# A change to a kernel

A Trainium2 kernel in Tile. Each change is traced through the code before it is run; then its result is given, and at the end why.

## The inputs

From the reference program:

~~~python
D_MODEL = 1024
BATCH = 1
SEQ = 256
DEPTH = 2
CTX_LEN = 256
GRID_W = 64
N_MIXERS = 4
N_SUB = 3
N_MOD = 3 * N_SUB
D_FF = 2816
RMS_EPS = 1e-6
NEG_INF = -1e30
ROPE_BASE = 10000.0
S5_GROUP = 16
S5_GROUPS = D_MODEL // S5_GROUP
S5_STATE = 64
S5_DT_MIN = 1e-3
S5_DT_MAX = 1e-1
DIFF_HEAD_DIM = 64
DIFF_HEADS = D_MODEL // (2 * DIFF_HEAD_DIM)
Q_BLOCK = 128
NA_HEADS = 16
NA_HEAD_DIM = D_MODEL // NA_HEADS
WIN_H = 8
WIN_W = 16
HG_EXPAND = 128
HG_HEADS = D_MODEL // HG_EXPAND
HG_CHUNK = 64
kernel_name = "hybrid_s5_diffattn_natten_hgrn2_macaron_dit"
f32 = jnp.float32
~~~

The reference program's inputs, by name, type and shape:

~~~text
x: float32 [1, 256, 1024]
c: float32 [1, 1024]
ctx: float32 [1, 256, 1024]
c_ctx: float32 [1024]
w_ada: float32 [2, 1024, 9216]
b_ada: float32 [2, 9216]
g_pre: float32 [2, 3, 1024]
g_post: float32 [2, 3, 1024]
w_ff1: float32 [2, 2, 1024, 2816]
w_ff3: float32 [2, 2, 1024, 2816]
w_ff2: float32 [2, 2, 2816, 1024]
s5_a_re: float32 [1, 2, 64, 64]
s5_a_im: float32 [1, 2, 64, 64]
s5_log_dt: float32 [1, 2, 64]
s5_b_re: float32 [1, 2, 64, 64, 16]
s5_b_im: float32 [1, 2, 64, 64, 16]
s5_c_re: float32 [1, 2, 64, 16, 64]
s5_c_im: float32 [1, 2, 64, 16, 64]
s5_d: float32 [1, 1024]
s5_w_glu: float32 [1, 1024, 1024]
s5_b_glu: float32 [1, 1024]
da_w_qkv: float32 [1, 1024, 3072]
da_w_o: float32 [1, 1024, 1024]
da_lam_q1: float32 [1, 64]
da_lam_k1: float32 [1, 64]
da_lam_q2: float32 [1, 64]
da_lam_k2: float32 [1, 64]
da_subln: float32 [1, 128]
na_w_qkv: float32 [0, 1024, 3072]
na_w_o: float32 [0, 1024, 1024]
na_rpb: float32 [0, 16, 15, 31]
hg_w_qig: float32 [0, 1024, 3072]
hg_w_f: float32 [0, 2, 1024, 1024]
hg_b_f: float32 [0, 2, 1024]
hg_lb_logits: float32 [2, 1024]
hg_gnorm: float32 [0, 128]
hg_w_o: float32 [0, 1024, 1024]
~~~

## The kernel

This version passes the check below. Parts that the changes do not touch are left out, as marked.

~~~python
import math
from contextlib import ExitStack, contextmanager
import numpy as np
import concourse.bass as bass
import concourse.tile as tile
from concourse import mybir
F32 = mybir.dt.float32
F32R = mybir.dt.float32r
I32 = mybir.dt.int32
AF = mybir.ActivationFunctionType
ALU = mybir.AluOpType
PSUM = bass.MemoryType.PSUM
AX = mybir.AxisListType
D = 1024
# ... lines 15 to 21 stand in the diff
    def __init__(self, tc, a, es):
        self.tc, self.nc, self.a, self.es = tc, tc.nc, a, es
        self.pools()
        self.consts()
    def pool(self, name, bufs, **kw):
        return self.es.enter_context(self.tc.tile_pool(name=name, bufs=bufs, **kw))
    def pools(self):
        p = self.pool("per", 1)
        self.per = p
        self.x = p.tile([128, 2, ND, H], F32, name="x")
        self.y = p.tile([128, 2, ND, H], F32, name="y")
        self.hb_p = self.pool("hbp", 1)
# ... lines 34 to 40 stand in the diff
    def new_hb(self):
        self.hb = self.hb_p.tile([128, 2, 2, ND, H], F32R, name="hb", tag="hb")
    def consts(self):
        nc, p, a = self.nc, self.per, self.a
        w = a["cst"].shape[1]
        self.cst = p.tile([128, w], F32, name="cst")
        nc.sync.dma_start(self.cst, a["cst"])
        c = self.cst
        self.eye = c[:, 0:128]
        self.neye = c[:, 128:256]
        self.ones = c[:, 256:384]
        self.sel1 = c[:, 384:385]
        self.sel2 = c[:, 386:388]
        self.vec = p.tile([128, a["vec"].shape[1]], F32, name="vec")
        nc.sync.dma_start(self.vec, a["vec"])
        v = self.vec
# ... lines 57 to 62 stand in the diff
        ck = self.nrm_p.tile([128, ND, 2], F32, name="ck")
        nc.sync.dma_start(ck, self.a["cvk"])
        nc.gpsimd.memset(self.sk, 0.0)
# ... lines 66 to 72 stand in the diff
        nc = self.nc
        for nb in range(2):
            po = bank()
            for kh in range(2):
                st = self.stage_p.tile([128, 4, 512], F32, name="stg")
                nc.sync.dma_start(st, self.a["wada0"][nb0 + nb, kh].rearrange("p (k n) -> p k n", k=4))
                for j in range(4):
                    nc.tensor.matmul(po[32 * j:32 * j + 32, :], self.sk[:, 4 * kh + j, :], st[:, j, :],
                                     start=(kh == 0), stop=(kh == 1))
            ev = tmp()
            nc.scalar.activation(out=ev, in_=po, func=AF.Copy)
            pt = self.ps_st.tile([128, 4, 2], F32, name="st")
            for q in range(4):
                nc.tensor.matmul(pt[:, q, :], ev[:, 128 * q:128 * q + 128], self.sel2, start=True, stop=True)
            nc.scalar.activation(out=self.mod[:, l, s, k, 4 * nb:4 * nb + 4, :], in_=pt, func=AF.Copy)
    def mod_job(self, l, s, k, d, after=None):
# ... lines 89 to 92 left out
        w = self.ada_p.tile([128, D], F32, name="wad")
        nc.sync.dma_start(w, self.a["wadat"][((l * 3 + s) * 3 + k) * ND + d - 16])
        for h in range(2):
            if l == 1 and s == 2 and h == 0:
                continue
            jk = self.ada_p.tile([128, D], mybir.dt.bfloat16, name="wjk", bufs=1)
            nc.vector.tensor_tensor_reduce(out=jk, in0=w, in1=self.sb[:, h, :], op0=ALU.mult, op1=ALU.add,
                                           scale=1.0, scalar=0.0, accum_out=self.mod[:, l, s, k, d, h:h + 1])
    def mod_fin(self, l, s, kinds, hs=(0, 1)):
        nc = self.nc
        for k in kinds:
            for h in hs:
                m = self.mod[:, l, s, k, :, h]
                nc.vector.tensor_tensor(out=m, in0=m, in1=self.bada[:, l, s, k, :], op=ALU.add)
                if k == 1:
                    nc.vector.scalar_tensor_tensor(out=m, in0=m, scalar=1.0, in1=self.gpre[:, l, s, :],
                                                   op0=ALU.add, op1=ALU.mult)
                if k == 2:
                    nc.vector.scalar_tensor_tensor(out=m, in0=m, scalar=(1.0 if s == 1 else 0.5),
                                                   in1=self.gpost[:, l, s, :], op0=ALU.mult, op1=ALU.mult)
    def stat_begin(self):
        return self.ps_st.tile([128, H], F32, name="st")
    def stat_add(self, part, k, src):
        nc = self.nc
        sq = self.sq_p.tile([128, H], F32, name="sq")
        nc.scalar.activation(out=sq if len(src.shape) == 2 else sq.rearrange("p (t c) -> p t c", t=8), in_=src, func=AF.Square)
        j = k % 4
        nc.tensor.matmul(part[32 * j:32 * j + 32, :], self.ones[:, 0:32], sq, start=(k < 4), stop=(k >= 4))
# ... lines 121 to 140 left out
    def stat_end(self, part):
        nc = self.nc
        sb = self.nrm_p.tile([128, H], F32, name="sb_")
        nc.vector.tensor_copy(sb, part)
        cm = self.ps_st.tile([128, 2], F32, name="st")
        for t in range(2):
            nc.tensor.matmul(cm[:, t:t + 1], sb[:, 128 * t:128 * t + 128], self.sel1, start=True, stop=True)
# ... lines 148 to 154 left out
        bc = self.ps_st.tile([128, H], F32, name="st")
# ... lines 156 to 165 left out
    def post(self, l, s, h, part, mixed=False):
        nc = self.nc
        bc = self.stat_end(part).rearrange("p (t c) -> p t c", t=8)
# ... lines 169 to 177 left out
    def pre(self, l, s, h, split=True, mixed=False):
        nc = self.nc
        part = self.stat_begin()
        for k in range(ND):
            self.stat_add(part, k, self.x[:, h, k])
        bc = self.stat_end(part)
# ... lines 184 to 195 left out
    def split(self, hi, lo, src):
        self.act_last = self.nc.scalar.activation(out=hi, in_=src, func=AF.Copy)
        self.last = self.nc.vector.tensor_tensor(out=lo, in0=src, in1=hi, op=ALU.subtract)
    def wload(self, src, n, widths, eng=None):
        nc = self.nc
        st = self.stage_p.tile([128, n], F32, name="stg")
        (eng or nc.sync).dma_start(st, src)
        out, o = [], 0
        for w in widths:
            hi = self.w_p.tile([128, w], F32R, name="wh")
            lo = self.w_p.tile([128, w], F32R, name="wl")
            self.split(hi, lo, st[:, o:o + w])
# ... lines 208 to 211 left out
    @contextmanager
    def behind(self):
        with self.tc.issue_after(self.conv[0]), self.tc.issue_after(self.conv[1]):
            yield
    def wseq(self, items):
        q = []
        for it in items:
            q.append(self.wload(*it))
            if len(q) == 2:
                yield q.pop(0)
        yield q.pop(0)
    def mm3(self, out, w, rhs, first, last):
        nc = self.nc
        (wh, wl), (xh, xl) = w, rhs
        nc.tensor.matmul(out, wh, xh, start=first, stop=False)
        nc.tensor.matmul(out, wh, xl, start=False, stop=False)
        nc.tensor.matmul(out, wl, xh, start=False, stop=last)
    def ffn(self, l, s, hs, jobs=lambda es: []):
        nc, a = self.nc, self.a
        fi = 2 * l + (s // 2)
        nh = len(hs)
        N = H * nh
        both = nh == 2
        hsl = slice(0, 2) if both else hs[0]
        gch = {}
        def hk(k, h=None):
# ... lines 238 to 244 stand in the diff
            acc = es.enter_context(self.tc.tile_pool(name="acc", bufs=2, space=PSUM))
            if l == 0 and s == 0:
                for k in range(2):
                    self.mod_pe(2 * k, 0, 0, k, lambda: mm.tile([128, 512], F32, name="mm"),
                                lambda: sp.tile([128, 512], F32, name="gf"))
# ... lines 250 to 262 stand in the diff
                pend, f = [], 0
                for p, nf in enumerate(PARTS):
                    for i in range(nf):
                        yield a["w13"][fi, f], 2048, (1024, 1024)
# ... lines 267 to 276 stand in the diff
                st = next(wq)
                return [(w[0].rearrange("p (k m) -> p k m", k=ND), w[1].rearrange("p (k m) -> p k m", k=ND))
                        for w in st]
            def mms1(ps, ws, h=None):
                for z, w in zip(ps, ws):
                    o = z if h is None else z[:, h, :]
                    for k in range(ND):
                        self.mm3(o, (w[0][:, k], w[1][:, k]), hk(k, h), k == 0, k == ND - 1)
            def act1(f, ps):
                z1, z3 = ps
# ... lines 287 to 289 left out
                nc.vector.tensor_tensor(out=gf, in0=si, in1=z3, op=ALU.mult)
                gh = gp.tile([128, nh, H], F32R, name="gh")
                gl = gp.tile([128, nh, H], F32R, name="gl")
                self.split(gh, gl, gf)
                gch[f] = (gh, gl)
            def psz():
                return [mm.tile([128, nh, H], F32, name="mm") for _ in range(2)]
# ... lines 297 to 316 stand in the diff
                            o = acc.tile([128, nh, H], F32, name="acc")
                        for i in range(nf):
                            g = gch[f0 + i]
                            if last:
                                g = tuple(t[:, hs.index(h)] for t in g)
                            self.mm3(o, (w[d][0][:, i], w[d][1][:, i]), g, i == 0, i == nf - 1)
                        if last:
# ... lines 324 to 326 left out
                        else:
# ... lines 328 to 330 left out
                            if first:
                                nc.scalar.activation(out=yd, in_=o, func=AF.Copy)
                            else:
                                nc.vector.tensor_tensor(out=yd, in0=yd, in1=o, op=ALU.add)
                    if last:
                        yield h, parts[h]
            f = 0
            pend = None
            first2 = []
            if both:
                first2 = [(load1(0), psz()), (load1(1), psz())]
                for h in hs:
                    for k in range(ND):
                        for ws, ps in first2:
                            for z, w in zip(ps, ws):
                                self.mm3(z[:, h], (w[0][:, k], w[1][:, k]), hk(k, h), k == 0, k == ND - 1)
            for p, nf in enumerate(PARTS):
                f0 = f
                for _ in range(nf):
                    if f < len(first2):
                        ps = first2[f][1]
                    else:
                        ws, ps = load1(f), psz()
                        mms1(ps, ws)
                    with self.behind():
                        act1(f, ps)
                    while jobs and done < total * (f + 1) / NFF:
                        w, job = jobs.pop(0)
                        done += w
                        job()
                    if pend:
                        for _ in ff2(*pend):
                            pass
                        pend = None
                    f += 1
                pend = (p, f0, nf, p == len(PARTS) - 1)
            for h, part in ff2(*pend):
                yield h, part
# ... lines 369 to 433 left out
    def s5_alloc(self, es):
# ... lines 435 to 439 left out
        self.l8 = self.per.tile([128, 2, 2, 64], F32, name="l8")
        p = es.enter_context(self.tc.tile_pool(name="s5p", bufs=1))
# ... lines 442 to 444 left out
    def s5_powers(self):
        with self.tc.tile_pool(name="s5a", bufs=1) as p:
            yield from self.s5_powers_(p, self.q0, self.pc, self.pq)
    def s5_powers_(self, p, q0, pc, pq):
# ... lines 449 to 451 left out
        are, aim, ldt = in_[:, 0], in_[:, 1], in_[:, 2]
        tt = p.tile([128, 8, 64], F32, name="tt")
        t = [tt[:, i] for i in range(8)]
        P = p.tile([128, 2, 9, 64], F32, name="P")
# ... lines 456 to 459 left out
        yield
        nc.vector.tensor_tensor(out=dt, in0=aim, in1=dt, op=ALU.mult)
        self.sincos(t[4], t[6], dt, t[:4])
        yield
# ... lines 464 to 467 left out
        for n in (1, 2, 4):
            src = [P[:, c, 1:1 + n] for c in range(2)]
            fac = [P[:, c, n].unsqueeze(1).to_broadcast([128, n, 64]) for c in range(2)]
            self.cmul(P[:, 0, n + 1:2 * n + 1], P[:, 1, n + 1:2 * n + 1], *src, *fac, tt[:, 0:n], tt[:, 4:4 + n])
# ... lines 472 to 475 left out
        yield
# ... lines 477 to 490 left out
        for c in range(2):
            nc.scalar.activation(out=pc[0:64, c], in_=P[0:64, c, 0:8], func=AF.Copy)
            nc.scalar.activation(out=Q[64:128, c], in_=P[64:128, c, 1:9], func=AF.Copy)
            for k in range(8):
                nc.scalar.activation(out=pc[64:128, c, k], in_=P[64:128, c, 7 - k], func=AF.Copy)
                nc.scalar.activation(out=Q[0:64, c, k], in_=P[0:64, c, 8 - k], func=AF.Copy)
        yield
# ... lines 498 to 500 left out
        yield
    def s5_out_maps(self, es):
        nc, a, q0, pc, kb = self.nc, self.a, self.q0, self.pc, self.kb
        p = es.enter_context(self.tc.tile_pool(name="s5c", bufs=2))
        bd = [p.tile([128, 2, 2, 32], F32, name=f"bd{i}", bufs=1) for i in range(2)]
# ... lines 506 to 508 left out
        for q in range(4):
            kk = p.tile([128, 4, 128], F32, name="kk", bufs=1)
            for b in range(4 * q, 4 * q + 4):
                po = self.ps_st.tile([128, 128], F32, name="st")
                for j2 in range(2):
# ... lines 514 to 518 left out
                    bb = p.tile([128, 2, 2, 16], F32, name="bb", bufs=1)
                    u = p.tile([128, 2, 2, 16], F32, name="u", bufs=1)
                    self.cmul(bb[:, 0], bb[:, 1], io[:, 0, 0], io[:, 0, 1], *qn, u[:, 0], u[:, 1], eng=nc.gpsimd)
                    d = bd[j2]
                    for r in range(2):
                        nc.scalar.activation(out=d[64 * r:64 * r + 64, :, :, 16 * r:16 * r + 16],
                                             in_=bb[64 * r:64 * r + 64].transpose([0, 2, 1, 3]), func=AF.Copy)
# ... lines 526 to 528 left out
                    w1 = p.tile([128, 2, 8, 16], F32, name="w1", bufs=1)
                    w2 = p.tile([128, 2, 8, 16], F32, name="w2", bufs=1)
                    self.cmul(cw[:, :, 0], cw[:, :, 1], *cc, *pp, w1, w2, eng=nc.gpsimd, neg=True)
# ... lines 532 to 537 left out
                    yield
                nc.scalar.activation(out=kk[:, b - 4 * q], in_=po, func=AF.Copy)
# ... lines 540 to 542 left out
                nc.sync.dma_start(kbv[j, :, bq, 112:240], kk[r:r + 16])
                nc.sync.dma_start(kbv[j, :, bq, 0:112], kk[r + 16:r + 32, :, 0:112])
                nc.gpsimd.dma_start(kbv[j, :, bq, 112:128], kk[r + 16:r + 32, :, 112:128], accum_op=ALU.add)
            yield
        for s in range(8):
            o = (7 - s) * 16
            dst = self.ts[:, 16 * s:16 * s + 16].rearrange("b n (j e) -> b (n j) e", j=4)
            src = kb.rearrange("b n j m -> b (n j) m")[:, :, o:o + 128]
# ... lines 551 to 558 stand in the diff
            nc.sync.dma_start(io, self.a["s5bc"][b2, :, 0])
            bx = p.tile([128, 2, 2, 8, 16], F32, name="bx")
            bi = [io[:, c].unsqueeze(2).to_broadcast([128, 2, 8, 16]) for c in range(2)]
            pp = [pq[:, c, :, g].transpose([0, 2, 1]).unsqueeze(3).to_broadcast([128, 2, 8, 16]) for c in range(2)]
            w1 = p.tile([128, 2, 8, 16], F32, name="w1", bufs=1)
            w2 = p.tile([128, 2, 8, 16], F32, name="w2", bufs=1)
            self.cmul(bx[:, :, 0], bx[:, :, 1], *bi, *pp, w1, w2)
            po = ps.tile([128, 512], F32, name="acc")
            for i in range(4):
                nc.tensor.transpose(po[:, 128 * i:128 * i + 128], bx[:, i // 2, i % 2].rearrange("p t n -> p (t n)"), self.eye)
            bw = p.tile([128, 512], F32, name="bw")
# ... lines 570 to 576 stand in the diff
            p = es.enter_context(tc.tile_pool(name="p5", bufs=1))
            p2 = es.enter_context(tc.tile_pool(name="p52", bufs=2))
# ... lines 579 to 588 stand in the diff
            nc.gpsimd.memset(init, 0.0)
            dsk = self.vec[:, 240:248]
            bgl = self.vec[:, 248:256]
            def regroup(h):
                e = nc.vector.tensor_copy if h == 0 else (lambda o, i: nc.scalar.activation(out=o, in_=i, func=AF.Copy))
                for q in range(2):
                    W = p2.tile([128, 8, 8, 16], F32, name="W", bufs=1)
                    hv = self.y[:, h].rearrange("p k t -> p (k t)").rearrange("p (t k c) -> p t (k c)", t=8, k=ND)
                    for t4 in range(2):
                        po = bank().rearrange("p (t m) -> p t m", t=4)
                        for t in range(4):
                            tau = 4 * t4 + t
                            nc.tensor.transpose(po[:, t], hv[:, tau, 128 * q:128 * q + 128], self.eye)
                        nc.scalar.activation(out=W[:, :, 4 * t4:4 * t4 + 4].transpose([0, 2, 1, 3]),
                                             in_=po.rearrange("p t (g n) -> p t g n", g=8), func=AF.Copy)
                    for g4 in range(2):
                        po = bank().rearrange("p (t m) -> p t m", t=4)
                        for g in range(4):
                            gl = 4 * g4 + g
                            nc.tensor.transpose(po[:, g], W[:, gl].rearrange("p t n -> p (t n)"), self.eye)
                        e(U[h][:, q, 4 * g4:4 * g4 + 4], po)
            def stage(scr, b, n, w):
                st = self.stage_p.tile([128, n, w], F32, name="stg")
                nc.sync.dma_start(st, scr[b:b + n].transpose([1, 0, 2]))
                return st
            def wide(scr, b):
# ... lines 615 to 628 stand in the diff
                            for j in range(4):
                                nc.tensor.matmul(po[32 * j:32 * j + 32, b], U[h][:, q, gl, 32 * j:32 * j + 32],
                                                 bw[b][:, 256 * j:256 * j + 256], start=True, stop=True)
                        sc = p2.tile([128, 4, 128], F32, name="sc")
                        nc.vector.tensor_copy(sc, po.rearrange("p b (c m) -> p (b c) m", c=2))
                        pt = bank().rearrange("p (q m) -> p q m", q=4)
                        for q in range(4):
                            nc.tensor.transpose(pt[:, q], sc[:, q], self.eye)
                        pv = pt.rearrange("p (b r) (j c) -> p b r j c", b=2, j=4)
                        for b in range(2):
                            g = 4 * (2 * b2 + b)
                            for r in range(2):
                                o = S[h][64 * r:64 * r + 64, :, :, g:g + 4].transpose([0, 2, 3, 1])
                                if r:
                                    o = rev(o)
                                src = pv[64 * r:64 * r + 64, b]
                                if r == 0:
# ... lines 646 to 673 stand in the diff
                    for b4 in range(2):
                        b0 = 8 * q + 4 * b4
                        po = bank().rearrange("p (b m) -> p b m", b=4)
                        tb = stage(self.ts, b0, 4, 512).rearrange("p b (j m) -> p b j m", j=4)
                        for b in range(4):
                            B = b0 + b
                            cb = wide(self.cs, B).rearrange("p (j c m) -> p j c m", j=4, c=2)
                            gl = B - 8 * q
# ... lines 682 to 685 left out
                            for c in range(2):
                                for j in range(4):
                                    nc.tensor.matmul(o[32 * j:32 * j + 32], HC[:, 64 * c + 4 * B + j], cb[:, j, c],
                                                     start=False, stop=(c == 1))
                        nc.scalar.activation(out=ys[:, :, 4 * b4:4 * b4 + 4].transpose([0, 2, 1, 3]),
                                             in_=po.rearrange("p b (t n) -> p b t n", t=8), func=AF.Copy)
                    for t4 in range(2):
                        pt = bank().rearrange("p (t j c) -> p t j c", t=4, j=4)
# ... lines 694 to 699 left out
            def glu(h):
                z = p.tile([128, 2, ND, H], F32R, name="z")
                for q in range(2):
                    for k in range(4 * q, 4 * q + 4):
                        yk = self.yv(h, True)[:, k]
                        hk = [z[:, c, k].rearrange("p (t c) -> p t c", t=8) for c in range(2)]
                        nc.scalar.activation(out=yk, in_=yk, func=AF.Gelu_apprx_tanh)
                        self.split(*hk, yk)
                part = self.stat_begin()
                wq = self.wseq((a["wglu"][d2], 2048, (1024, 1024)) for d2 in range(4))
                for d2 in range(4):
                    for i, (wh, wl) in enumerate(next(wq)):
                        d = 2 * d2 + i
                        wh, wl = (t.rearrange("p (k m) -> p k m", k=ND) for t in (wh, wl))
                        po = bank()[:, 0:H]
                        for k in range(ND):
                            self.mm3(po, (wh[:, k], wl[:, k]), (z[:, 0, k], z[:, 1, k]), k == 0, k == ND - 1)
                        sg = p2.tile([128, H], F32, name="sg")
                        nc.scalar.activation(out=sg, in_=po, func=AF.Sigmoid, bias=bgl[:, d:d + 1])
                        yd = self.yv(h, True)[:, d]
# ... lines 720 to 738 stand in the diff
        NH = 8
        lam_init = 0.8 - 0.6 * math.exp(-0.3)
        C, L = 0, 1
        with ExitStack() as es:
            ps = es.enter_context(tc.tile_pool(name="psa", bufs=2, space=PSUM))
            ps2 = es.enter_context(tc.tile_pool(name="psb", bufs=2, space=PSUM))
            p = es.enter_context(tc.tile_pool(name="pa", bufs=1))
            p2 = es.enter_context(tc.tile_pool(name="pa2", bufs=2))
            mm = lambda w=512: ps.tile([128, w], F32, name="mm")
            V = p.tile([128, 4, D], F32, name="V")
# ... lines 749 to 770 left out
            wq = self.wseq((b, 2048, (1024, 1024)) for b in blocks)
            def values(cq):
                w = next(wq) + next(wq)
                for h in (C, L):
                    for t in range(2):
# ... lines 776 to 782 left out
                        nc.scalar.activation(out=V[:, 2 * h + t, 512 * cq:512 * cq + 512], in_=po, func=AF.Copy)
            def heads(hd):
                (kh, kl), (qh, ql) = (tuple(t.rearrange("p (k m) -> p k m", k=ND) for t in g)
                                      for g in next(wq))
                pk = mm()
                for k in range(ND):
                    self.mm3(pk, (kh[:, k], kl[:, k]), tuple(self.hb[:, :, j, k] for j in range(2)),
                             k == 0, k == ND - 1)
                pq = mm(H)
                for k in range(ND):
                    self.mm3(pq, (qh[:, k], ql[:, k]), tuple(self.hh(L, j)[:, k] for j in range(2)), k == 0, k == ND - 1)
                kf = p2.tile([128, 2, H], F32, name="kf", bufs=1)
                r = p2.tile([128, 2, H], F32, name="r", bufs=1)
                nc.scalar.activation(out=kf[:, 0], in_=pk[:, 0:H], func=AF.Copy)
                nc.scalar.activation(out=r[:, 0], in_=pk[:, H:], func=AF.Copy)
                nc.scalar.activation(out=r[:, 1], in_=pq, func=AF.Copy)
                sw = p2.tile([128, 2, H], F32, name="sw", bufs=1)
# ... lines 800 to 804 left out
                ks = [p2.tile([128, 2, H], F32R, name=f"ks{j}") for j in range(2)]
# ... lines 806 to 812 left out
            def probs(hd, t, ks, z):
                po = ps2.tile([128, 2, 512], F32, name="sc", bufs=1)
# ... lines 815 to 819 left out
                mx = p2.tile([128, 2], F32, name="mx")
                nc.vector.tensor_reduce(out=mx, in_=po, op=ALU.max, axis=AX.X)
                nc.vector.tensor_scalar(out=mx, in0=mx, scalar1=-0.125, scalar2=None, op0=ALU.mult)
                pr = p2.tile([128, 2, 512], F32, name="pr")
                sm = p2.tile([128, 2], F32, name="sm")
# ... lines 825 to 832 left out
                pt = ps2.tile([128, 4, 128], F32, name="pt", bufs=1)
                for i in range(4):
                    nc.tensor.transpose(pt[:, i], pr[:, 0, 128 * i:128 * i + 128], self.eye)
                at = p2.tile([128, 4, 128], F32, name="at")
                nc.scalar.activation(out=at, in_=pt, func=AF.Copy)
                oo = ps2.tile([128, 128], F32, name="oo", bufs=1)
                for i in range(4):
                    nc.tensor.matmul(oo, at[:, i], V[:, i, 128 * hd:128 * hd + 128], start=(i == 0), stop=(i == 3))
                nc.vector.tensor_copy(o_sb[t][:, hd], oo)
            values(0)
            pend = None
# ... lines 844 to 849 left out
            for t in range(2):
                v = p2.tile([128, NH], F32, name="v8")
# ... lines 852 to 855 left out
                rr = p2.tile([128, NH], F32, name="r8")
# ... lines 857 to 860 left out
                for q in range(2):
# ... lines 862 to 864 left out
                    of = p2.tile([128, 4, 128], F32, name="at")
                    nc.scalar.activation(out=of, in_=pt, func=AF.Copy, scale=sub)
                    self.split(*(self.hh(C, j)[:, 4 * q:4 * q + 4, 128 * t:128 * t + 128] for j in range(2)), of)
            part = self.stat_begin()
            for d2 in range(4):
                for i, g in enumerate(next(wq)):
# ... lines 871 to 873 left out
                    for k in range(ND):
                        self.mm3(po, (wh[:, k], wl[:, k]), (self.hh(C, 0)[:, k], self.hh(C, 1)[:, k]), k == 0, k == ND - 1)
                    nc.scalar.activation(out=self.y[:, L, d], in_=po, func=AF.Copy)
                    self.stat_add(part, d, self.y[:, L, d])
            return part
def rev(ap):
    d = list(ap.ap)
    st, n = d[-1]
    return bass.AP(ap.tensor, ap.offset + st * (n - 1), d[:-1] + [[-st, n]])
def body(tc, a, out, stop=None):
    with ExitStack() as es:
        n = Net(tc, a, es)
# ... lines 886 to 889 left out
        L, C = 1, 0
# ... lines 891 to 893 left out
        def mods(*spec):
            def job(l, s, k, d):
                return 2.3, lambda: n.mod_job(l, s, k, d, n.last.ins)
            return [job(l, s, k, d) for l, lst in zip(spec[::2], spec[1::2]) for s, k in lst for d in range(ND)]
        def steps(g, n, w):
            return [(w, lambda: next(g, None)) for _ in range(n)]
        def mix(*lists):
            order = sorted(((i + 0.5) / len(l), k, i) for k, l in enumerate(lists) for i in range(len(l)))
# ... lines 902 to 916 stand in the diff
            for h in range(2):
                nc.vector.tensor_copy(n.x[:, h].rearrange("p k (t c) -> p k t c", t=8), n.yv(h, True))
# ... lines 919 to 925 stand in the diff
            if stop == "01":
                continue
            n.pre(0, 2, h)
        if stop == "ymix0":
            return dumpm()
        if stop == "01":
            return dump()
        for h, part in n.ffn(0, 2, (C, L), lambda es: mods(0, [(2, 2)], 1, [(0, 0), (0, 1), (0, 2), (1, 0), (1, 1)])):
            if h == C:
                n.mod_fin(0, 2, (2,))
                n.mod_fin(1, 0, (0, 1))
            n.post(0, 2, h, part)
# ... lines 938 to 941 left out
        for h, part in n.ffn(1, 0, (C, L), lambda es: mods(1, [(1, 2), (2, 0), (2, 1), (2, 2)])):
            if h == C:
                n.mod_fin(1, 0, (2,))
                n.mod_fin(1, 1, (0, 1))
            n.post(1, 0, h, part)
# ... lines 947 to 950 left out
        n.mod_fin(1, 1, (2,), (L,))
        n.mod_fin(1, 2, (0, 1, 2), (L,))
        part = n.attn()
# ... lines 954 to 957 left out
        n.post(1, 1, L, part)
# ... lines 959 to 961 left out
        for h, part in n.ffn(1, 2, (L,)):
            n.post(1, 2, h, part)
# ... lines 964 to 966 left out
def tok(x):
    return np.ascontiguousarray(x.T.reshape(ND, 128, 32, 8).transpose(1, 0, 3, 2).reshape(128, ND, H))
def untok(y):
    return np.ascontiguousarray(y.reshape(128, ND, 8, 32).transpose(1, 0, 3, 2).reshape(D, H).T)
def col(v):
    return v.reshape(-1, 128).T
def pack(i):
    a = {}
    f = np.float32
    a["xin"] = np.stack([tok(i["ctx"][0]), tok(i["x"][0])])
    cv = np.stack([i["c_ctx"], i["c"][0]])
    a["cv"] = cv
    a["cvk"] = np.ascontiguousarray(cv.reshape(2, ND, 128).transpose(2, 1, 0))
    wa = i["w_ada"]
    a["wada0"] = np.ascontiguousarray(
        wa[0][:, np.r_[0:2048, 5120:8192]].reshape(2, 4, 128, 10, 512).transpose(3, 0, 2, 1, 4).reshape(10, 2, 128, 2048))
    a["wadat"] = np.ascontiguousarray(
        wa.reshape(2, D, 72, 128).transpose(0, 2, 3, 1).reshape(144, 128, D)[16:])
    gi = np.arange(64).reshape(2, 4, 8).transpose(0, 2, 1).reshape(-1)
    lam = [i["s5_a_re"][0], i["s5_a_im"][0], np.broadcast_to(i["s5_log_dt"][0][:, :, None], (2, 64, 64))]
    a["s5v"] = np.ascontiguousarray(np.stack([v[:, gi].transpose(0, 2, 1).reshape(128, 64) for v in lam], 1))
    bri = np.stack([i["s5_b_re"][0], i["s5_b_im"][0]])[:, :, gi]
    cri = np.stack([i["s5_c_re"][0], i["s5_c_im"][0]])[:, :, gi]
    bc = np.stack([bri.transpose(1, 3, 2, 0, 4), cri.transpose(1, 4, 2, 0, 3)])
    a["s5bc"] = np.ascontiguousarray(
        bc.reshape(2, 128, 32, 2, 2, 16).transpose(2, 1, 0, 4, 3, 5)).reshape(32, 128, 2, 2, 2, 16)
    a["wglu"] = np.ascontiguousarray(
        i["s5_w_glu"][0].reshape(ND, 128, 4, 2, 128).transpose(2, 1, 3, 0, 4).reshape(4, 128, 2048))
    a["dalam"] = np.stack([i["da_lam_" + k][0] for k in ("q1", "k1", "q2", "k2")])
    wq = i["da_w_qkv"][0].reshape(ND, 128, 3, 8, 128)
    a["wkq"] = np.ascontiguousarray(wq[:, :, [1, 0]].transpose(3, 1, 2, 0, 4).reshape(8, 128, 2048))
    a["wv"] = np.ascontiguousarray(
        i["da_w_qkv"][0][:, 2 * D:].reshape(2, 4, 128, 2, 512).transpose(3, 0, 2, 1, 4).reshape(2, 2, 128, 2048))
    a["wo"] = np.ascontiguousarray(
        i["da_w_o"][0].reshape(8, 128, 4, 2, 128).transpose(2, 1, 3, 0, 4).reshape(4, 128, 2048))
    n_f = 16
    inv = np.float32(10000.0) ** (-np.arange(n_f, dtype=f) / n_f)
    t = np.arange(H).reshape(32, 8).T.reshape(-1)
    ang = np.concatenate([(t // 64).astype(f)[:, None] * inv, (t % 64).astype(f)[:, None] * inv], -1).astype(f)
    cs, sn = np.cos(ang).T, np.sin(ang).T
    d = np.arange(128) % 64
    sign = np.where(d % 2 == 0, f(-1), f(1))[:, None]
    a["rope"] = np.ascontiguousarray(np.stack([cs[d // 2], sn[d // 2] * sign], 1).astype(f))
    a["vec"] = np.ascontiguousarray(np.concatenate(
        [col(i["b_ada"].reshape(-1)), col(i["g_pre"].reshape(-1)), col(i["g_post"].reshape(-1)),
         col(i["s5_d"][0]), col(i["s5_b_glu"][0]), i["da_subln"][0].reshape(128, 1)], axis=1))
    eye = np.eye(128, dtype=f)
    sel1 = np.zeros((128, 2), f)
    sel1[::32, 0] = 1.0 / D
    sel2 = np.zeros((128, 2), f)
    sel2[0::32, 0] = 1
    sel2[1::32, 1] = 1
    a["cst"] = np.ascontiguousarray(np.concatenate([eye, eye * f(-1.0 / 8192), np.ones((128, 128), f), sel1, sel2], axis=1))
    w13 = np.stack([i["w_ff1"].reshape(4, D, 2816), i["w_ff3"].reshape(4, D, 2816)], 1)
# ... lines 1021 to 1030 stand in the diff
    from concourse.bass_utils import run_bass_kernel_spmd
    arrays = pack({k: np.asarray(v) for k, v in inputs.items()})
    nc = bacc.Bacc("TRN2", target_bir_lowering=False, num_devices=1)
    aps = {k: nc.dram_tensor(k, v.shape, mybir.dt.from_np(v.dtype), kind="ExternalInput").ap()
           for k, v in arrays.items()}
    out = nc.dram_tensor("out", [1, 128, ND, H], F32, kind="ExternalOutput").ap()
    with tile.TileContext(nc, schedule_with_timeline_sim=True) as tc:
        body(tc, aps, out)
    r = run_bass_kernel_spmd(nc, [arrays], core_ids=[0])
    return untok(r.results[0]["out"][0])[None]
~~~

## The check

Each version is built for the chip and then run in the instruction-level simulator with its race detector on. The run must end, and the outputs must be finite and agree with the reference within bounds. A version can fail by a data race, a semaphore race, a deadlock, NaN or inf, wrong values, a read of memory that it has not written, or a refusal by the build. The simulator fills memory that was never written with NaN and refuses most reads of bytes that still belong to an earlier tile. Tile gives a tile its slot at its first write; tiles of one tag take their slots in the order in which the code first writes them, while other ready work may be reordered; a deadlock over slots is found when the kernel is built. The race detector takes semaphore waits and drains, with what follows from them, as order. Queue order serves between TensorE's matmuls and transposes, except in the row-tile case below; on another engine it does not order a compute instruction's write after an earlier compute instruction's read, whatever the distance. It also counts as data races, when nothing orders them, two engines on one PSUM bank and 32-partition quadrant, reads included; two matmuls from different row tiles of one tiling mode into one bank and quadrant; and two Pool instructions in which different Q7 cores both read or both write the same 16 partitions, the cores being counted from each operand's start partition. A wait on an engine's compute instruction covers its earlier compute instructions. Most reads of SBUF or PSUM bytes last written under another tensor's name are refused, padding included.

## Change 1, to the kernel above

~~~diff
--- before.py
+++ after.py
@@ -15,7 +15,7 @@
 ND = 8
 H = 256
 NFF = 22
-PARTS = (6, 6, 6, 4)
+PARTS = (2, 4, 4, 4, 4, 4)
 EPS = 1e-6
 MAGIC = 12582912.0
 class Net:
@@ -34,7 +34,7 @@
         self.new_hb()
         self.mod = p.tile([128, 2, 3, 3, ND, 2], F32, name="mod")
         self.stage_p = self.pool("stage", 2)
-        self.w_p = self.pool("w", 4)
+        self.w_p = self.pool("w", 6)
         self.sq_p = self.pool("sq", 2)
         self.nrm_p = self.pool("nrm", 2)
         self.ps_st = self.pool("ps_st", 2, space=PSUM)
@@ -57,6 +57,12 @@
         self.bada = v[:, 0:144].rearrange("p (l s k d) -> p l s k d", l=2, s=3, k=3)
         self.gpre = v[:, 144:192].rearrange("p (l s d) -> p l s d", l=2, s=3)
         self.gpost = v[:, 192:240].rearrange("p (l s d) -> p l s d", l=2, s=3)
+    @contextmanager
+    def at(self, p):
+        tc = self.tc
+        q, tc.cur_priority = tc.cur_priority, p
+        yield
+        tc.cur_priority = max(q, tc.cur_priority)
     def mod_setup(self):
         nc = self.nc
         self.sk = self.per.tile([128, ND, 32], F32, name="sk")
@@ -66,7 +72,7 @@
         nc.scalar.activation(out=self.sk[:, :, 0:2], in_=ck, func=AF.Silu)
     def mod_setup2(self):
         nc = self.nc
-        self.sb = self.per.tile([128, 2, D], F32, name="sb")
+        self.sb = self.ada_p.tile([128, 2, D], F32, name="sb", bufs=1)
         nc.scalar.dma_start(self.sb, self.a["cv"].unsqueeze(0).to_broadcast([128, 2, D]))
         nc.scalar.activation(out=self.sb, in_=self.sb, func=AF.Silu)
     def mod_pe(self, nb0, l, s, k, bank, tmp):
@@ -238,7 +244,7 @@
             i = hsl if h is None else h
             return tuple(self.hb[:, i, j, k] for j in range(2))
         with ExitStack() as es:
-            gp = es.enter_context(self.tc.tile_pool(name="g", bufs=7))
+            gp = es.enter_context(self.tc.tile_pool(name="g", bufs=5))
             sp = es.enter_context(self.tc.tile_pool(name="si", bufs=2))
             self.ada_p = es.enter_context(self.tc.tile_pool(name="ada", bufs=2))
             mm = es.enter_context(self.tc.tile_pool(name="mm", bufs=4, space=PSUM))
@@ -250,13 +256,14 @@
                 self.mod_fin(0, 0, (0, 1))
                 for h in hs:
                     self.pre(l, s, h)
-                self.mod_setup2()
                 self.s5_alloc(es)
                 for _ in self.s5_powers():
                     pass
                 for _ in self.s5_in_maps(es, acc):
                     pass
             jobs = jobs(es)
+            if jobs:
+                self.mod_setup2()
             total = sum(w for w, _ in jobs)
             done = 0.0
             def order():
@@ -267,10 +274,8 @@
                         f += 1
                         yield from pend
                         pend = []
-                    if nf == 6:
-                        pend = [(a["w2a"][fi, p, d], 1536, (768, 768)) for d in range(4)]
-                    else:
-                        pend = [(a["w2b"][fi, d], 2048, (1024, 1024)) for d in range(2)]
+                    w2 = [a["w2a"][fi]] if p == 0 else [a["w2b"][fi, p - 1, d] for d in range(2)]
+                    pend = [(b, 2048, (1024, 1024)) for b in w2]
                 yield from pend
             wq = self.wseq(order())
             def load1(f):
@@ -297,20 +302,18 @@
             def ff2(p, f0, nf, last):
                 first = p == 0
                 w = {}
-                if nf == 4:
-                    for dq in range(2):
-                        for i, g in enumerate(next(wq)):
-                            for j in range(2):
-                                w[4 * dq + 2 * i + j] = tuple(
-                                    t.rearrange("p (d f m) -> p d f m", d=2, f=4)[:, j] for t in g)
+                nd = 8 // nf
+                def load2():
+                    for g in next(wq):
+                        for j in range(nd):
+                            w[len(w)] = tuple(t.rearrange("p (d f m) -> p d f m", d=nd, f=nf)[:, j] for t in g)
                 parts = {}
                 for h in (hs if last else (None,)):
                     if last:
                         parts[h] = self.stat_begin()
                     for d in range(ND):
-                        if nf == 6 and d % 2 == 0:
-                            for j, g in enumerate(next(wq)):
-                                w[d + j] = tuple(t.rearrange("p (f m) -> p f m", f=6) for t in g)
+                        if d not in w:
+                            load2()
                         if last:
                             o = acc.tile([128, H], F32, name="acc")
                         else:
@@ -551,8 +554,10 @@
             nc.sync.dma_start(dst, src)
             yield
     def s5_in_maps(self, es, ps):
+        with self.tc.tile_pool(name="s5i", bufs=2) as p:
+            yield from self.s5_in_maps_(p, ps)
+    def s5_in_maps_(self, p, ps):
         nc, pq = self.nc, self.pq
-        p = es.enter_context(self.tc.tile_pool(name="s5i", bufs=2))
         for b2 in range(32):
             g = slice(2 * b2, 2 * b2 + 2)
             io = p.tile([128, 2, 2, 16], F32, name="io")
@@ -570,7 +575,7 @@
             nc.scalar.activation(out=bw, in_=po, func=AF.Copy)
             nc.sync.dma_start(self.bs[b2 // 2, :, 512 * (b2 % 2):512 * (b2 % 2) + 512], bw)
             yield
-    def s5(self):
+    def s5(self, p0):
         nc, a, tc = self.nc, self.a, self.tc
         with ExitStack() as es:
             ps = es.enter_context(tc.tile_pool(name="ps5", bufs=6, space=PSUM))
@@ -579,10 +584,8 @@
             bank = lambda: ps.tile([128, 512], F32, name="mm")
             U = [p.tile([128, 2, 8, 128], F32, name=f"U{h}") for h in range(2)]
             buf = self.hb_p.tile([128, 2, 4096], F32, name="s5b", tag="hb")
-            S0 = buf[:, 0].rearrange("p (s c g) -> p s c g", s=32, c=2)
-            S1 = p.tile([128, 32, 2, 64], F32, name="S1")
-            S = [S0, S1]
-            HC = buf[:, 1].rearrange("p (q c) -> p q c", c=32)
+            S = [buf[:, h].rearrange("p (s c g) -> p s c g", s=32, c=2) for h in range(2)]
+            HC = p.tile([128, 128, 32], F32, name="HC")
             init = p.tile([128, 2, 64], F32, name="init")
             m1 = p.tile([128, 2, 64], F32, name="m1")
             m2 = p.tile([128, 2, 64], F32, name="m2")
@@ -615,14 +618,14 @@
                 st = self.w_p.tile([128, 1024], F32, name="ws", tag=("wh", "wl")[b % 2])
                 nc.sync.dma_start(st, scr[b])
                 return st
-            def inputs():
+            def inputs(h):
                 for b2 in range(8):
                     if b2 % 4 == 3:
                         st = stage(self.bs, 2 * b2, 2, 1024)
                         bw = [st[:, 0], st[:, 1]]
                     else:
                         bw = [wide(self.bs, 2 * b2 + i) for i in range(2)]
-                    for h in range(2):
+                    if True:
                         po = bank().rearrange("p (b m) -> p b m", b=2)
                         for b in range(2):
                             q, gl = divmod(2 * b2 + b, 8)
@@ -646,28 +649,33 @@
                                     nc.vector.tensor_copy(o, src)
                                 else:
                                     nc.scalar.activation(out=o, in_=src, func=AF.Copy)
-            def scan(h):
+            def scan(h, copies):
                 s = S[h]
                 st = init if h == 0 else S[0][:, 31]
                 for i in range(32):
-                    if i % 8 == 0:
-                        for r in range(2):
-                            o = HC[64 * r:64 * r + 64, :, i if r == 0 else 31 - i]
-                            nc.scalar.activation(out=o, in_=st[64 * r:64 * r + 64].rearrange("p c g -> p (c g)"), func=AF.Copy)
                     sw = bass.AP(st.tensor, st.offset + 64 * st.ap[-1][0], [st.ap[0], [-64, 2], [1, 64]])
                     nc.vector.tensor_tensor(out=m1, in0=st, in1=self.l8[:, 0], op=ALU.mult)
                     nc.vector.tensor_tensor(out=m2, in0=sw, in1=self.l8[:, 1], op=ALU.mult)
                     nc.vector.tensor_tensor(out=m1, in0=m1, in1=s[:, i], op=ALU.add)
                     nc.vector.tensor_tensor(out=s[:, i], in0=m1, in1=m2, op=ALU.add)
                     st = s[:, i]
-                    if i % 8 == 6:
-                        for r in range(2):
-                            c0 = i - 5 if r == 0 else 30 - i
-                            o = HC[64 * r:64 * r + 64, :, c0:c0 + 7]
-                            if r:
-                                o = rev(o)
-                            src = s[64 * r:64 * r + 64, i - 6:i + 1].rearrange("p s c g -> p (c g) s")
-                            nc.scalar.activation(out=o, in_=src, func=AF.Copy)
+                    if copies:
+                        hcopy(h, i)
+            def hcopy(h, i):
+                s = S[h]
+                if i % 8 == 0:
+                    st = s[:, i - 1] if i else init if h == 0 else S[0][:, 31]
+                    for r in range(2):
+                        o = HC[64 * r:64 * r + 64, :, i if r == 0 else 31 - i]
+                        nc.scalar.activation(out=o, in_=st[64 * r:64 * r + 64].rearrange("p c g -> p (c g)"), func=AF.Copy)
+                if i % 8 == 6:
+                    for r in range(2):
+                        c0 = i - 5 if r == 0 else 30 - i
+                        o = HC[64 * r:64 * r + 64, :, c0:c0 + 7]
+                        if r:
+                            o = rev(o)
+                        src = s[64 * r:64 * r + 64, i - 6:i + 1].rearrange("p s c g -> p (c g) s")
+                        nc.scalar.activation(out=o, in_=src, func=AF.Copy)
             def outputs(h):
                 for q in range(2):
                     ys = p2.tile([128, 8, 8, 16], F32, name="ys")
@@ -720,19 +728,20 @@
                         nc.vector.tensor_tensor(out=yd, in0=yd, in1=sg.rearrange("p (t c) -> p t c", t=8), op=ALU.mult)
                         self.stat_add(part, d, yd)
                 return part
-            regroup(0)
+            with self.at(p0):
+                regroup(0)
+                inputs(0)
+                scan(0, True)
             regroup(1)
-            inputs()
-            scan(0)
-            for i, (ss, k) in enumerate(((1, 2), (2, 0), (2, 1))):
-                self.mod_pe(4 + 2 * i, 0, ss, k, bank, lambda: p2.tile([128, 512], F32, name="sc"))
+            inputs(1)
+            scan(1, False)
             outputs(0)
-            scan(1)
-            self.mod_fin(0, 1, (2,))
-            self.mod_fin(0, 2, (0, 1))
+            part = glu(0)
+            for i in range(32):
+                hcopy(1, i)
+            yield 0, part
             outputs(1)
             self.new_hb()
-            yield 0, glu(0)
             yield 1, glu(1)
     def attn(self):
         nc, a, tc = self.nc, self.a, self.tc
@@ -902,15 +911,18 @@
             return [lists[k][i] for _, k, i in order]
         def jobs0(es):
             o = n.s5_out_maps(es)
-            return mix(steps(o, 45, 3.0), mods(0, [(0, 2), (1, 0), (1, 1)]))
+            return mix(steps(o, 45, 3.0), mods(0, [(0, 2), (1, 0), (1, 1), (1, 2), (2, 0), (2, 1)]))
         for h, part in n.ffn(0, 0, (C, L), jobs0):
             if h == C:
                 n.mod_fin(0, 0, (2,))
-                n.mod_fin(0, 1, (0, 1))
+                n.mod_fin(0, 1, (0, 1, 2))
+                n.mod_fin(0, 2, (0, 1))
             n.post(0, 0, h, part)
             if stop == "00":
                 continue
             n.pre(0, 1, h, split=False, mixed=True)
+            if h == C:
+                p0 = tc.cur_priority
         if stop == "00":
             return dump()
         def dumpm():
@@ -919,7 +931,7 @@
             dump()
         if stop == "h0":
             return dumpm()
-        for h, part in n.s5():
+        for h, part in n.s5(p0):
             if stop == "ymix0":
                 continue
             n.post(0, 1, h, part, mixed=True)
@@ -1021,10 +1033,9 @@
     a["w13"] = np.ascontiguousarray(
         w13.reshape(4, 2, ND, 128, NFF, 128).transpose(0, 4, 3, 1, 2, 5).reshape(4, NFF, 128, 2048))
     w2 = i["w_ff2"].reshape(4, NFF, 128, 4, 2, 128)
-    a["w2a"] = np.ascontiguousarray(
-        w2[:, :18].reshape(4, 3, 6, 128, 4, 2, 128).transpose(0, 1, 4, 3, 5, 2, 6).reshape(4, 3, 4, 128, 1536))
+    a["w2a"] = np.ascontiguousarray(w2[:, :2].reshape(4, 2, 128, 8, 128).transpose(0, 2, 3, 1, 4).reshape(4, 128, 2048))
     a["w2b"] = np.ascontiguousarray(
-        w2[:, 18:].reshape(4, 4, 128, 2, 2, 2, 128).transpose(0, 3, 2, 4, 5, 1, 6).reshape(4, 2, 128, 2048))
+        w2[:, 2:].reshape(4, 5, 4, 128, 2, 4, 128).transpose(0, 1, 4, 3, 5, 2, 6).reshape(4, 5, 2, 128, 2048))
     return a
 def kernel(**inputs):
     import concourse.bacc as bacc
~~~

### Trace

1. The diff in order.
   - `PARTS` becomes (2, 4, 4, 4, 4, 4). It sums to 22.
   - `w_p` goes from 4 to 6 bufs (tags `wh`, `wl`); `g` goes from 7 to 5.
   - `at(p)` is new and sets `tc.cur_priority` to `p` for its block, then to the larger of the old and the current value.
   - `sb` moves from `per` to `ada_p`, bufs=1; `mod_setup2` runs in each `ffn` that has jobs.
   - `order`, `ff2`, `w2a` and `w2b` are re-laid out.
   - `s5i` becomes a scoped pool.
   - In `s5`, `S` is both halves of `buf` (tag `hb`), `HC` is its own tile in `p`, and `S1` goes. `inputs(h)` is per half, `hcopy` is split out of `scan`, three `mod_pe` calls go, and the tail is reordered around `yield 0` and `self.new_hb()`.
   - `body` adds jobs (1,2), (2,0), (2,1), moves the `mod_fin` calls, and records `p0`.

2. Weight layout, first part: `w2[:, :2].reshape(4, 2, 128, 8, 128).transpose(0, 2, 3, 1, 4)` is [fi, row, d, f, m]. Each 1024-wide half holds 4 d × 2 f × 128. In `load2`, nf=2 gives nd=4 and m=128; two groups fill w[0..7] from one load. The right-hand side is evaluated before `len(w)`, so the keys run 0, 1, 2 and so on. This agrees with `order`, which gives one block at p=0.

3. Later parts: `reshape(4, 5, 4, 128, 2, 4, 128).transpose(0, 1, 4, 3, 5, 2, 6)` is [fi, p, half, row, d, f, m]. Each load holds 4 d × 4 f × 128 = 2048. With nd=2 each group gives two d, so d=0 loads keys 0..3 and d=4 loads keys 4..7. `order` gives two blocks at `p - 1`, 0..4. Values agree.

4. Does the queue order still match? At p=1 `order` yields w13[2], then w2a, then w13[3]. The consumer has `first2` for f=0 and 1, then `load1(2)`, `act1`, and `ff2(0, 0, 2, False)`, which takes w2a. For the last part, `pend` is yielded after w13[21] and taken by the final `ff2`. With two halves in that call, loads A and B hold 4 `wh` tiles and nothing follows them, so 6 slots suffice. For a middle part, A, B and the prefetched next block are 6 tiles. It fits.

5. `g` with 5 bufs: `gch[f]` of a part of 4 plus the next part's first chunk, which `act1` writes before `ff2` reads the part, is 5 live `gh` and 5 live `gl`. Exactly enough.

6. New `mod` jobs: `wadat` index ((0*3+1)*3+2)*8+d-16 = 24+d is in range, as are (2,0) and (2,1). All jobs are popped by f=21, because the target there is the whole total. `mod_fin(0, 1, (0, 1, 2))` and `mod_fin(0, 2, (0, 1))` follow in the h == C branch. `sb` is loaded and passed through Silu in each `ffn` with jobs; only `ffn(1, 2, (L,))` has none. Each read has its write.

7. SBUF space: `w` grows by 2 tags × 2 slots × 4 KiB = 16 KiB; `per` loses 8 KiB of `sb`, and `HC` (128 × 32 × 4 = 16 KiB) replaces `S1` (32 × 2 × 64 × 4 = 16 KiB). In `ffn`, `g` loses 8 KiB, `sb` returns, and `s5i` is given back before the main loop. The sum cannot be formed with the lines left out.

8. Scan: at i=0 `hcopy` copies `init` or `S[0][:, 31]` into column 0 (or 31); at i=6 c0=1 takes s[0..6] into columns 1..7; at i=8 s[7]; at i=30 c0=25 takes s[24..30]. All 32 columns are written. `scan(1, False)` leaves `HC` to h=0 until `outputs(0)` has read it; the later `hcopy(1, i)` calls are traced after it and Tile orders that write after the reads. Column count and order hold.

9. The tail. Before, the order was `outputs(1)`, `self.new_hb()`, `yield 0, glu(0)`, `yield 1, glu(1)`. Now it is `part = glu(0)`, 32 `hcopy(1, i)`, `yield 0, part`, `outputs(1)`, `self.new_hb()`, `yield 1, glu(1)`. What does the consumer do at `yield 0`? By the printed lines `for h, part in n.s5(p0)` calls `n.post(0, 1, h, part, mixed=True)` and then `n.pre(0, 2, h)`, with the default `split=True`.

10. Which `hb` does that `pre` use? The writing lines of `pre` are left out. Still, `ffn(0, 2, (C, L))` reads `self.hb[:, i, j, k]` through `hk`, `pre` is called for both halves just before, and `attn` reads `self.hb` and `self.hh` likewise, so `pre` with split fills `self.hb`. At `yield 0`, `self.hb` is still the tile that the `new_hb()` in `pools` made, the one `ffn(0, 0)` read. The new tile is made only after `yield 0` returns.

11. Slots: `self.hb_p = self.pool("hbp", 1)` has one slot for tag `hb`. Three tiles share it: old `hb`, `s5b` (`buf`) and new `hb`. `inputs(0)` first writes `buf`, which needs old `hb` released, and that release depends on all accessors of old `hb`.

12. Old `hb` now has a late accessor: the split of `pre(0, 2, C)`. That needs x[:, 0] from `post`, which needs `part` from `glu(0)`, which needs y from `outputs(0)`, which needs `HC`, filled from `S[0]`, a half of `buf`. So `buf`'s first write waits for old `hb`'s release, which waits for a write that depends on `buf`. The cycle does not depend on the schedule, and `at(p0)` cannot break it. A slot cycle is met when the kernel is built.

13. If the builder let the late write through, the C half would sit in the old tile while `ffn(0, 2)` read both halves of the new one, whose C half nobody writes. That would be an unwritten or foreign read, later than the cycle.

14. Remaining places. `ps5` keeps 6 banks and `ps_st` 2, as before. At `yield 0`, `part` holds one `st` slot and `stat_end`'s `cm` the other; `bc` takes a slot after `sb` is copied. The priority in `at` only reorders ready work, and tag order still follows the code.

15. Weighing: weights, loads and job indices agree. The moved `yield 0` ahead of `self.new_hb()` gives old `hb` an accessor that depends on `buf`, in a one-slot pool. The expected first failure is a slot deadlock found at build; a read of unwritten `hb` stands behind it, and a space refusal cannot be excluded.

Verdict before the run: it deadlocks (chance of passing: 5 in 100).

### Result

The version deadlocked.

~~~text
DeadlockException: Deadlock detected!
Tile s5b_5111 (needed by I-5187, InstTensorCopy from kernel.py::649) is waiting for a slot of tag 'hb' of pool 'hbp' (bufs=1); all of that tag's slots are held by hb_63.
Tile stg_5715 (needed by I-5716, InstDMACopy from kernel.py::615) is waiting for a slot of tag 'stg' (without tag= or offset=, a tile's tag is its name) of pool 'stage' (bufs=2); all of that tag's slots are held by stg_5333, stg_5621.
Tile ws_5691 (needed by I-5692, InstDMACopy from kernel.py::619) is waiting for a slot of tag 'wh' of pool 'w' (bufs=6); all of that tag's slots are held by ws_5309, ws_5549, ws_5573, ws_5597, ws_5643, ws_5667.
Tile ws_5693 (needed by I-5694, InstDMACopy from kernel.py::619) is waiting for a slot of tag 'wl' of pool 'w' (bufs=6); all of that tag's slots are held by ws_5311, ws_5551, ws_5575, ws_5599, ws_5645, ws_5669.
Tile mm_5313 (needed by I-5314, InstMatmult from kernel.py::633) is waiting for a slot of tag 'mm' (without tag= or offset=, a tile's tag is its name) of pool 'ps5' (bufs=6); all of that tag's slots are held by mm_5182, mm_5206, mm_5230, mm_5252, mm_5276, mm_5300.
If the tiles on a line above must be live at the same time, raise bufs= for their tag or give some of them another tag.
  line 1048, in kernel: with tile.TileContext(nc, schedule_with_timeline_sim=True) as tc:
~~~

## Trying a fix

Steps 10 to 12 found it: `s5b_5111`, needed by I-5187 at line 649, waits for the one `hbp` slot, held by `hb_63`, which the consumer uses at `yield 0`. The `stg`, `ws` and `mm` waits follow. `self.new_hb()` must precede that yield, after the last `hcopy(1, i)`.

~~~diff
--- before.py
+++ after.py
@@ -740,7 +740,7 @@
             for i in range(32):
                 hcopy(1, i)
+            self.new_hb()
             yield 0, part
             outputs(1)
-            self.new_hb()
             yield 1, glu(1)
     def attn(self):
~~~

The old `hb` is then last used before `s5`, so `buf` can take its slot. Every printed use of `buf` is traced before `self.new_hb()`; `outputs(1)` reads `HC`, and both `pre` calls fill one new tile. No tile or byte is added. Left are a use of `hb` in left-out lines of `outputs`, a slot cycle that `at(p0)` brings, and a space refusal, all less likely than a pass. Chance of passing: 82 in 100.

The patched version passed the check.

The run confirms the order and the space; the patched version was not run on a chip. The patch cures the fault and gives up no part of the change. That `self.new_hb()` must come "after the last `hcopy(1, i)`" is false: a slot is given at first write, so the call need only precede the yield. That both `pre` calls fill one tile was inferred past left-out lines; that the other waits follow was not traced.

## Why change 1 failed

A tile's slot is freed only after all its accessors, and where the tag has one slot, the next tile of the tag cannot be first written before that. An accessor whose input comes from that next tile therefore closes a cycle. The rule comes from the one slot of `hbp`, the shared tag and the message. Before the change, `self.new_hb()` stood ahead of the first yield, so the consumer's write went to the new tile.

On a chip. The build stops while the instructions are being ordered, so no program exists and nothing reaches a chip.

The trace in hindsight. Step 12 decided it, with 9 to 11 supplying the order and the single slot. The recounts agree: 16 KiB more in `w`, 8 KiB less in `g`, `HC` and `S1` both 16 KiB, index 24+d, columns 25 to 31 at i=30, and 6 `wh` tiles at the peak.

Step 10's claim that `pre` writes `self.hb`, and step 12's links through `post` and `outputs`, rest partly on left-out lines; the slot held in the message and the passing run support them. Step 13's unwritten C half was not run; in the patched version both halves likely go to the new tile. The space doubt of steps 7 and 15 is settled: the patched version keeps the same pools and builds.

To carry over. When a `yield` moves across a tile re-allocation in a one-slot pool, list what the consumer reads or writes at that yield and under which tile. An access to the old tile, read or write, that depends on the next tenant of its slot is a deadlock.
